# A change to a kernel

A Trainium2 kernel in Tile. Each change is traced through the code before it is run; then its result is given, and at the end why.

## The inputs

From the reference program:

~~~python
D_MODEL = 1024
BATCH = 1
SEQ = 512
DEPTH = 1
DEC_BATCH = 8
DEC_SEQ = 4
PAST_LEN = 4096
PAGE_SIZE = 128
MIX_WIDTH = D_MODEL
RET_WIDTH = MIX_WIDTH // 2
CONV_WIDTH = MIX_WIDTH - RET_WIDTH
RET_HEADS = 4
RET_DK = RET_WIDTH // RET_HEADS
RET_DV = RET_WIDTH // RET_HEADS
RET_CHUNK = 128
ROPE_BASE = 10000.0
CONV_K = 31
IN_WIDTH = 4 * RET_WIDTH + 2 * CONV_WIDTH
PEER_HEADS = 8
N_KEYS = 128
N_EXPERTS = N_KEYS * N_KEYS
PEER_DQ = 256
PEER_TOPK = 16
PEER_BLOCK = 128
ALPHA = (2.0 * DEPTH) ** 0.25
BETA = (8.0 * DEPTH) ** -0.25
LN_EPS = 1e-5
kernel_name = "hymba_retnet_conformer_peer_step"
_drawn_inputs = setup_inputs
def setup_inputs(seed: int = 0) -> dict:
    key = jax.random.key(seed)
    ks = jax.random.split(key, 24)
    def nrm(k, shape, scale):
        return jax.random.normal(k, shape, jnp.float32) * scale
    s_in = D_MODEL ** -0.5
    w_in = jnp.concatenate([
        nrm(ks[0], (DEPTH, D_MODEL, RET_WIDTH), s_in),
        nrm(ks[1], (DEPTH, D_MODEL, RET_WIDTH), s_in),
        nrm(ks[2], (DEPTH, D_MODEL, RET_WIDTH), s_in * BETA),
        nrm(ks[3], (DEPTH, D_MODEL, RET_WIDTH), s_in),
        nrm(ks[4], (DEPTH, D_MODEL, CONV_WIDTH), s_in),
        nrm(ks[5], (DEPTH, D_MODEL, CONV_WIDTH), s_in),
    ], axis=-1)
    return {
        "x_prompt": nrm(ks[6], (BATCH, SEQ, D_MODEL), 1.0),
        "x_sample": nrm(ks[7], (DEC_BATCH, DEC_SEQ, D_MODEL), 1.0),
        "state_retention": nrm(ks[8], (DEPTH, DEC_BATCH, RET_HEADS, RET_DK, RET_DV), 0.3),
        "cache_conv": nrm(ks[9], (DEPTH, DEC_BATCH, CONV_K - 1, CONV_WIDTH), 0.5),
        "w_in": w_in,
        "b_in": nrm(ks[10], (DEPTH, IN_WIDTH), 0.02),
        "dw_kernel": nrm(ks[11], (DEPTH, CONV_K, CONV_WIDTH), CONV_K ** -0.5),
        "dw_bias": nrm(ks[12], (DEPTH, CONV_WIDTH), 0.02),
        "conv_ln_g": 1.0 + nrm(ks[13], (DEPTH, CONV_WIDTH), 0.02),
        "conv_ln_b": nrm(ks[14], (DEPTH, CONV_WIDTH), 0.02),
        "w_out": nrm(ks[15], (DEPTH, MIX_WIDTH, D_MODEL), MIX_WIDTH ** -0.5 * BETA),
        "ln1_g": 1.0 + nrm(ks[16], (DEPTH, D_MODEL), 0.02),
        "ln1_b": nrm(ks[17], (DEPTH, D_MODEL), 0.02),
        "w_query": nrm(ks[18], (DEPTH, D_MODEL, PEER_HEADS * PEER_DQ), s_in),
        "sub_keys_1": nrm(ks[19], (DEPTH, PEER_HEADS, N_KEYS, PEER_DQ // 2), (PEER_DQ // 2) ** -0.5),
        "sub_keys_2": nrm(ks[20], (DEPTH, PEER_HEADS, N_KEYS, PEER_DQ // 2), (PEER_DQ // 2) ** -0.5),
        "peer_u": nrm(ks[21], (DEPTH, N_EXPERTS, D_MODEL), s_in),
        "peer_v": nrm(ks[22], (DEPTH, N_EXPERTS, D_MODEL), BETA * PEER_HEADS ** -0.5),
        "ln2_g": 1.0 + nrm(ks[23], (DEPTH, D_MODEL), 0.02),
        "ln2_b": nrm(jax.random.fold_in(key, 99), (DEPTH, D_MODEL), 0.02),
    }
def setup_inputs(seed=0):
    import zlib
    import numpy as np
    out = dict(_drawn_inputs(seed))
    spreads = {}
    factors = {'dw_bias': 4.716,
     'conv_ln_g': 18.189,
     'conv_ln_b': 35.664,
     'ln2_g': 23.428,
     'ln2_b': 23.394}
    for name, (base, spread) in spreads.items():
        noise = np.random.default_rng([zlib.crc32(name.encode()), seed]).standard_normal(out[name].shape)
        drawn = base * np.exp(spread * noise) if base else spread * noise
        out[name] = __import__('jax').numpy.asarray(drawn.astype(out[name].dtype))
    for name, factor in factors.items():
        out[name] = (out[name] * factor).astype(out[name].dtype)
    return out
~~~

## The kernel

This version passes the check below. Parts that the changes do not touch are left out, as marked.

~~~python
from contextlib import ExitStack
from itertools import chain
import numpy as np
import concourse.bass as bass
import concourse.tile as tile
from concourse import mybir
from concourse._compat import with_exitstack
F32 = mybir.dt.float32
F32R = mybir.dt.float32r
BF = mybir.dt.bfloat16
HF = mybir.dt.float16
I32 = mybir.dt.int32
U32 = mybir.dt.uint32
I16 = mybir.dt.int16
AF = mybir.ActivationFunctionType
OP = mybir.AluOpType
AX = mybir.AxisListType
PSUM = bass.MemoryType.PSUM
D = 1024
NP, NS = 512, 32
NT = NP + NS
SB, SQ = 8, 4
H, DH, C = 4, 128, 128
CW, CK = 512, 31
PH, NK, TK = 8, 128, 16
PAST = 4096
ALPHA = 2.0 ** 0.25
EPS = 1e-5
NR = NT - 128
NG2 = NS + 128
ND = NR - NG2
TB = 8
GS = 2.0 ** 13
KX = 48
UV = 4
FREE = 30
TB_AT = (30, 34, 56, 80)
SECOND = 34
TURN = (88, 94)
EG = (32, 20, 44, 32)
E0S = (0, 32, 52, 96)
ROWS = [(a, TK // (a + 1)) for a in range(TK)]
NCAND = sum(n for _, n in ROWS)
def _consts():
    f = np.float32
    parts = {}
    pos = np.concatenate([np.arange(128), PAST + np.tile(np.arange(SQ), SB), np.arange(128, NP)]).astype(f)
# ... lines 48 to 66 left out
    for n, v in (("kc_s", (DH ** -0.5) * np.exp((SQ - 1.0 - si)[:, None] * lg)),
# ... lines 68 to 71 left out
        parts[n] = z
    parts["ident"] = np.eye(128)
    parts["onesm"] = np.full((128, 128), 1.0 / CW)
    late = ("ident",)
    off, arr = {}, []
    for part in (0, 1):
# ... lines 78 to 85 left out
GAMMA = [1.0 - 2.0 ** (-5.0 - h) for h in range(H)]
@with_exitstack
def tile_step(ctx: ExitStack, tc: tile.TileContext, a, o):
    nc = tc.nc
    V, S, T, G = nc.vector, nc.scalar, nc.tensor, nc.gpsimd
    per = ctx.enter_context(tc.tile_pool(name="per", bufs=1))
    gp = ctx.enter_context(tc.tile_pool(name="gp", bufs=3))
    gw = ctx.enter_context(tc.tile_pool(name="gw", bufs=3))
    wps, right = ExitStack(), ExitStack()
    wp = wps.enter_context(tc.tile_pool(name="wp", bufs=4, side="right", reuse_waits="tile"))
    sel = [right.enter_context(tc.tile_pool(name="sel", bufs=2, side="right"))]
    dr = ctx.enter_context(tc.tile_pool(name="dr", bufs=1, space=bass.MemoryType.DRAM))
    front = ExitStack()
    gx = front.enter_context(tc.tile_pool(name="gx", bufs=1, reuse_waits="tile"))
    fe = front.enter_context(tc.tile_pool(name="fe", bufs=1, reuse_waits="tile"))
    wk = front.enter_context(tc.tile_pool(name="wk", bufs=2, reuse_waits="tile"))
    ps = front.enter_context(tc.tile_pool(name="ps", bufs=5, space=PSUM, reuse_waits="tile"))
    ps0 = front.enter_context(tc.tile_pool(name="ps0", bufs=3, space=PSUM, reuse_waits="tile"))
    banks = [ps0]
    turn = [0]
    def mmps():
        turn[0] += 1
        return banks[turn[0] % len(banks)].tile([128, 512], F32, name="mm")
    xt_v = a["xT"]
    lead2 = gp.tile([128, 2048], F32, name="g")
    xT0 = lead2[:, 0:8 * 160].rearrange("p (k t) -> p k t", k=8)
    cst = [fe.tile([128, CONST.shape[1]], F32, name="cst"), per.tile([128, CONST2.shape[1]], F32, name="cst2")]
    def cc(n):
        part, c, w = COFF[n]
        return cst[part][:, c:c + w]
    cols = per.tile([128, 24 + 12 + 4 * CK], F32, name="cols")
    b_col = cols[:, 0:24]
    dwb, cg_g, cg_b = cols[:, 24:28], cols[:, 28:32], cols[:, 32:36]
    dw = cols[:, 36:].rearrange("p (m k) -> p m k", m=4)
    def load_w(view, c0, places=(), after=None):
        ws = []
        for q in range(2):
            w = wp.tile([128, 8, 256], F32, name="w") if not places or places[q] is None else places[q]
            load = nc.sync.dma_start(w, view[c0 // 256 + q])
            if after is not None:
                behind(load, after)
            ws.append(w)
        return ws
    def load_win(blk):
        return load_w(a["w_in"], blk * 512)
    blk = fe.tile([128, 8 * (NR - NS) + 8 * NR], F32, name="blk")
    kept = [blk[:, j * 2048:(j + 1) * 2048].rearrange("p (k e) -> p k e", k=8) for j in range(3)]
    W0 = {5: kept[0:2]}
    lo, hi = slice(0, 4), slice(4, 8)
    nc.scalar.dma_start(xT0[:, lo], xt_v[:, lo, 0:160])
    nc.sync.dma_start(kept[0][:, 0:2], a["w_in"][10, :, 0:2])
    nc.sync.dma_start(xT0[:, hi], xt_v[:, hi, 0:160])
    nc.sync.dma_start(kept[0][:, 2:8], a["w_in"][10, :, 2:8])
    nc.scalar.dma_start(cols, a["cols"])
    nc.sync.dma_start(kept[1], a["w_in"][11])
    def bc_row(name, src, n, pool=per, q=nc.scalar, after=None):
        t = pool.tile([128, n], F32, name=name)
        load = q.dma_start(t, bass.AP(tensor=src.tensor, offset=src.offset, ap=[[0, 128], [1, n]]))
        if after is not None:
            (await_ if q is nc.gpsimd else behind)(load, after)
        return t
    ident, onesm = cc("ident"), cc("onesm")
    def behind(ins, other):
        tc.add_manual_dep(ins.ins, other.ins.name, mybir.DependencyInfo(
            mybir.DependencyClass.NoSync, mybir.DependencyReason.DATA), reason="order")
    def await_(ins, other):
        tc.add_manual_dep(ins.ins, other.ins.name, mybir.DependencyInfo(
            mybir.DependencyClass.Sync, mybir.DependencyReason.DATA), reason="order")
    def small(name, shape, dt=F32, bufs=2):
        return wk.tile(shape, dt, name=name, bufs=bufs)
    iot = per.tile([128, NK, 2], HF, name="iot")
    G.iota(iot, pattern=[[1, NK], [0, 2]], base=0, channel_multiplier=0, allow_small_or_imprecise_dtypes=True)
    row = per.tile([128, NK], BF, name="row")
    G.iota(row, pattern=[[1, NK]], base=0, channel_multiplier=0, allow_small_or_imprecise_dtypes=True)
    mhalf = per.tile([128, 1], F32, name="mhalf")
    G.memset(mhalf, -0.5)
    eps_c = per.tile([128, 1], F32, name="eps_c")
    G.memset(eps_c, EPS)
    def rsqrt(dst, var):
        G.tensor_scalar(dst, var, EPS, None, op0=OP.add)
        G.tensor_tensor(dst, dst, mhalf[:dst.shape[0]].to_broadcast(list(dst.shape)), op=OP.pow)
    def pick(name, shape, dt=F32, bufs=2):
        return sel[0].tile(shape, dt, name=name, bufs=bufs if len(sel) < 2 else 1)
    u_p = fe.tile([128, 4, CK - 1 + NP], F32, name="u_p")
    G.memset(u_p[:, :, 0:CK - 1], 0.0)
    u_s = fe.tile([128, 4, SB, CK - 1 + SQ], F32, name="u_s")
    Rst = fe.tile([128, H, DH], F32, name="Rst")
    def project(w, m, xT, c0, n):
        p = mmps()
        for k in range(8):
            T.matmul(p[:, :n], w[m // 2][:, k, (m % 2) * 128:(m % 2 + 1) * 128], xT[:, k, c0:c0 + n],
                     start=(k == 0), stop=(k == 7))
        return p[:, :n]
    def rope(w, blk, xT, n, col0, outs):
        for h in range(H):
            p = project(w, h, xT, 0, n)
            b = b_col[:, blk * 4 + h:blk * 4 + h + 1]
            B = small("ropeB", [128, 416], bufs=1)[:, :n]
            for to, of in ((slice(0, 64), slice(64, 128)), (slice(64, 128), slice(0, 64))):
                ins = S.activation(B[to], p[of], AF.Identity, bias=b[of])
            for c0, c1, dst in outs:
                V.scalar_tensor_tensor(dst[:, h], p[:, c0:c1], b, cc("cos")[:, col0 + c0:col0 + c1], op0=OP.add,
                                       op1=OP.mult)
            V.tensor_mul(B, B, cc("sin")[:, col0:col0 + n])
            for c0, c1, dst in outs:
                V.tensor_add(dst[:, h], dst[:, h], B[:, c0:c1])
        return ins
    def glu(wcg, wca, xT, n, p0, s0=None, ms=range(4)):
        first = None
        for m in ms:
            p = project(wcg, m, xT, 0, n)
            sg = small("sg", [128, 416], bufs=1)
            ins = S.activation(sg[:, :n], p, AF.Sigmoid, bias=b_col[:, 20 + m:21 + m])
            first = first or ins
            p = project(wca, m, xT, 0, n)
            bca = b_col[:, 16 + m:17 + m]
            L = n if s0 is None else s0
            V.scalar_tensor_tensor(u_p[:, m, CK - 1 + p0:CK - 1 + p0 + L], p[:, 0:L], bca, sg[:, 0:L],
                                   op0=OP.add, op1=OP.mult)
            if s0 is not None:
                c = slice(s0, s0 + NS)
                V.scalar_tensor_tensor(u_s[:, m, :, CK - 1:], p[:, c].rearrange("p (b i) -> p b i", b=SB), bca,
                                       sg[:, c].rearrange("p (b i) -> p b i", b=SB), op0=OP.add, op1=OP.mult)
        return first
    def silu_gate(w, xT, n, outs, table):
        for m in range(4):
            p = project(w, m, xT, 0, n)
            b = b_col[:, 12 + m:13 + m]
            if table:
                for c0, c1, dst in outs:
                    S.activation(dst[:, m], p[:, c0:c1], AF.Silu, bias=b)
                continue
            sg = small("sg", [128, 416], bufs=1)
            S.activation(sg[:, :n], p, AF.Sigmoid, bias=b)
            for c0, c1, dst in outs:
                V.scalar_tensor_tensor(dst[:, m], p[:, c0:c1], b, sg[:, c0:c1], op0=OP.add, op1=OP.mult)
    def conv(y, L, p0, on_v=4):
        for m in range(on_v, 4):
            p = mmps()
            for k in range(CK):
                if k % 4 == 0:
                    dg = small("dg", [128, 4, 128])
                S.activation(dg[:, k % 4], ident, AF.Copy, scale=dw[:, m, k:k + 1])
                T.matmul(p[:, :L], dg[:, k % 4], u_p[:, m, p0 + k:p0 + k + L], start=(k == 0), stop=(k == CK - 1))
                if k % 4 == 3:
                    yield
            S.activation(y[:, m], p[:, :L], AF.Identity, bias=dwb[:, m:m + 1])
        for m in range(on_v):
            S.activation(y[:, m], u_p[:, m, p0:p0 + L], AF.Identity, bias=dwb[:, m:m + 1], scale=dw[:, m, 0:1])
            for k in range(1, CK):
                V.scalar_tensor_tensor(y[:, m], u_p[:, m, p0 + k:p0 + k + L], dw[:, m, k:k + 1], y[:, m],
                                       op0=OP.mult, op1=OP.add)
    def conv_s(y, after):
        yp = y.rearrange("p m (b i) -> p m b i", b=SB)
        for k in range(CK):
            w = dw[:, :, k].unsqueeze(2).unsqueeze(3).to_broadcast([128, 4, SB, SQ])
            if k == 0:
                behind(G.tensor_tensor(yp, u_s[:, :, :, 0:SQ], w, op=OP.mult), after)
                G.tensor_tensor(y, y, dwb.unsqueeze(2).to_broadcast([128, 4, NS]), op=OP.add)
                continue
            t = small("tap_s", [128, 4, SB, SQ], bufs=1)
            G.tensor_tensor(t, u_s[:, :, :, k:k + SQ], w, op=OP.mult)
            G.tensor_add(yp, yp, t)
    def conv_norm(y, n):
        pm = mmps()
        for m in range(4):
            T.matmul(pm[:, :n], onesm, y[:, m, :n], start=(m == 0), stop=(m == 3))
        pv = mmps()
        for m in range(4):
            V.tensor_sub(y[:, m, :n], y[:, m, :n], pm[:, :n])
            sq = small("sg", [128, 416], bufs=1)
            S.activation(sq[:, :n], y[:, m, :n], AF.Square)
            T.matmul(pv[:, :n], onesm, sq[:, :n], start=(m == 0), stop=(m == 3))
        rs = small("ropeB", [128, 416], bufs=1)
        S.activation(rs[:, :n], pv[:, :n], AF.Sqrt, bias=eps_c)
        V.reciprocal(rs[:, :n], rs[:, :n])
        for m in range(4):
            last = V.tensor_mul(y[:, m, :n], y[:, m, :n], rs[:, :n])
            S.activation(y[:, m, :n], y[:, m, :n], AF.Silu, bias=cg_b[:, m:m + 1], scale=cg_g[:, m:m + 1])
        return last
    bv, steps = [None], {}
    def project_v(w, xT, c0, n, v=None, after=None):
        p = mmps()
        for q in range(2):
            for k in range(8):
                mm = T.matmul(p[:n, q * 256:(q + 1) * 256], xT[:, k, c0:c0 + n], w[q][:, k, :], start=(k == 0),
                              stop=(k == 7))
                if after is not None:
                    behind(mm, after)
        if v is None:
            v = fe.tile([128, 512], F32, name="v", bufs=4)
        V.tensor_add(v[:n], p[:n], bv[0][:n])
        return v
    def head_norm(po, n, kind):
        st = small("hst", [128, H, 6])
        mv = small("hmv", [128, H, 2])
        for h in range(H):
            V.bn_stats(st[:n, h], po[:n, h * DH:(h + 1) * DH])
            V.bn_aggr(mv[:n, h], st[:n, h])
        rs = small("hrs", [128, H])
        V.tensor_mul(rs[:n], mv[:n, :, 1], cc("gq2_" + kind)[:n])
        rsqrt(rs[:n], rs[:n])
        V.tensor_mul(rs[:n], rs[:n], cc("gq_" + kind)[:n])
        nb = small("hnb", [128, H])
        steps[kind] = V.scalar_tensor_tensor(nb[:n], mv[:n, :, 0], -1.0, rs[:n], op0=OP.mult, op1=OP.mult)
        on = small("on", [128, 512])
        for h in range(H):
            S.activation(on[:n, h * DH:(h + 1) * DH], po[:n, h * DH:(h + 1) * DH], AF.Identity,
                         bias=nb[:n, h:h + 1], scale=rs[:n, h:h + 1])
        return on
    def gate_heads(on, n, gT, c0):
        pt = mmps().rearrange("p (h t) -> p h t", h=H)
        for h in range(H):
            T.transpose(pt[:, h, :n], on[:n, h * DH:(h + 1) * DH], ident[:n, :n])
        V.tensor_mul(gT[:, :, c0:c0 + n], gT[:, :, c0:c0 + n], pt[:, :, :n])
    def k_tokens(kT, c0, n, kind):
        pt = mmps()
        kt = small("ktok", [128, 512], bufs=1)
        for h in range(H):
            T.transpose(pt[:n, h * DH:(h + 1) * DH], kT[:, h, c0:c0 + n], ident)
        for h in range(H):
            S.activation(kt[:n, h * DH:(h + 1) * DH], pt[:n, h * DH:(h + 1) * DH], AF.Copy,
                         scale=cc("kc_" + kind)[:n, h:h + 1])
        return kt
    def scores(qT, kT, c0):
        pa = mmps()
        for h in range(H):
            T.matmul(pa[:, h * 128:(h + 1) * 128], kT[:, h, c0:c0 + C], qT[:, h, c0:c0 + C], start=True, stop=True)
        sc = small("sc", [128, 512])
        V.tensor_mul(sc, pa, cc("mask_p"))
        return sc
    def attend(chunk, sc, qT, v, c0):
        po = mmps()
        for h in range(H):
            hs = slice(h * DH, (h + 1) * DH)
            T.matmul(po[:, hs], sc[:, h * 128:(h + 1) * 128], v[:, hs], start=True, stop=(chunk == 0))
            if chunk:
                T.matmul(po[:, hs], qT[:, h, c0:c0 + C], Rst[:, h], start=False, stop=True)
        return po
    def advance(chunk, kt, v):
# ... lines 326 to 329 left out
        if chunk == 0:
            S.activation(Rst.rearrange("p h d -> p (h d)"), pk, AF.Copy)
        else:
            for h in range(H):
# ... lines 334 to 337 left out
    def load_states(b, r0, q=nc.scalar):
        return q.dma_start(r0, a["state_retention"][0, b:b + 2].rearrange("b h d e -> d b h e"))
    def retain_s(qT, kT, v, gT):
        n = NS
        pa = mmps()
        for h in range(H):
            T.matmul(pa[:n, h * n:(h + 1) * n], kT[:, h, 0:n], qT[:, h, 0:n], start=True, stop=True)
        yield
        sc = small("sc", [128, 512])
        V.tensor_mul(sc[:n, :H * n], pa[:n, :H * n], cc("mask_s")[:n])
        kt = k_tokens(kT, 0, n, "s")
        po = mmps()
        for h in range(H):
            T.matmul(po[:, h * n:(h + 1) * n], v[:n, h * DH:(h + 1) * DH], sc[:n, h * n:(h + 1) * n],
                     start=(h == 0), stop=False, skip_group_check=True)
        yield
        room = keys_or_scratch()
        for b, place in ((0, states), (6, states6), (2, room[:, 0:D]), (4, room[:, D:])):
            r0 = place.rearrange("p (b h e) -> p b h e", b=2, h=H)
            vx = [small("on", [128, 512]) for _ in range(2)]
            for j in range(2):
                S.activation(vx[j][:n], v[:n], AF.Copy, scale=cc("blk")[:n, b + j:b + j + 1])
            if b in (2, 4):
                load_states(b, r0, nc.sync)
            for h in range(H):
                for j in range(2):
                    cs = h * n + (b + j) * SQ
                    T.matmul(po[:, cs:cs + SQ], r0[:, j, h], qT[:, h, (b + j) * SQ:(b + j + 1) * SQ],
                             start=False, stop=(h == H - 1 and b + j == 5), skip_group_check=True)
                if h % 2:
                    yield
            for h in range(H):
                pk = mmps()[:, 0:256]
                for j in range(2):
                    T.matmul(pk[:, j * DH:(j + 1) * DH], kt[:n, h * DH:(h + 1) * DH], vx[j][:n, h * DH:(h + 1) * DH],
                             start=True, stop=True)
                V.scalar_tensor_tensor(r0[:, :, h], r0[:, :, h], float(GAMMA[h] ** SQ),
                                       pk.rearrange("p (b e) -> p b e", b=2), op0=OP.mult, op1=OP.add)
                if h % 2:
                    yield
            nc.sync.dma_start(o[4][0, b:b + 2].rearrange("b h d e -> d b h e"), r0)
        oT = small("oT", [128, 128], bufs=1)
        S.activation(oT[:, :H * n], po[:, :H * n], AF.Copy)
        pt = mmps()
        for h in range(H):
            T.transpose(pt[:n, h * DH:(h + 1) * DH], oT[:, h * n:(h + 1) * n], ident)
        on = head_norm(pt, n, "s")
        gate_heads(on, n, gT, 0)
    def caches():
        p = mmps()
        for m in range(4):
            T.transpose(p[:CK - 1, m * 128:(m + 1) * 128], u_p[:, m, NP:NP + CK - 1], ident)
        t = small("on", [128, 512])
        S.activation(t[:CK - 1], p[:CK - 1], AF.Copy)
        nc.sync.dma_start(o[3][0, 0], t[:CK - 1])
        un = small("oT", [128, 128], bufs=1)
        V.tensor_copy(un[:, :4 * NS].rearrange("p (m b i) -> p m b i", m=4, b=SB), u_s[:, :, :, CK - 1:])
        p = mmps()
        for m in range(4):
            T.transpose(p[:NS, m * 128:(m + 1) * 128], un[:, m * NS:(m + 1) * NS], ident)
        t = small("on", [128, 512])
        S.activation(t[:NS], p[:NS], AF.Copy)
        for b in range(SB):
            nc.sync.dma_start(o[5][0, b, CK - 1 - SQ:], t[b * SQ:(b + 1) * SQ])
        behind(nc.sync.dma_start(o[5][0, :, 0:CK - 1 - SQ], a["cache_conv"][0, :, SQ:]), lastk)
    def layer_norm(t, n, g, b, src=None, table=False):
        st = gw.tile([128, 2, 6], F32, name="lst", bufs=3)
        mv = gw.tile([128, 2], F32, name="lmv", bufs=3)
# ... lines 406 to 409 left out
        rs = gw.tile([128, 1], F32, name="lrs", bufs=3)
        if table:
            S.activation(rs[:n], mv[:n, 1:2], AF.Sqrt, bias=eps_c[:n])
        else:
            rsqrt(rs[:n], mv[:n, 1:2])
# ... lines 415 to 422 left out
    def residual(bank, xT, blocks, c0):
        for j, k in enumerate(blocks):
            T.matmul(bank[:, j * 128:(j + 1) * 128], xT[:, k, c0:c0 + 128], scaled, start=(j == 0), stop=False,
                     skip_group_check=True)
# ... lines 427 to 439 left out
    def mix_norm(x1, n, x1T, c0, src=None):
        layer_norm(x1, n, ln1[0], ln1[1], src)
        for q in range(2):
            pt = mmps().rearrange("p (k t) -> p k t", k=4)
            for k in range(4):
                last = T.transpose(pt[:, k, :n], x1[:n, (q * 4 + k) * 128:(q * 4 + k + 1) * 128], ident[:n, :n])
            S.activation(x1T[:, q * 4:q * 4 + 4, c0:c0 + n], pt[:, :, :n], AF.Copy)
        return last
    def keys_or_scratch():
        return sel[0].tile([128, 2 * D], F32, name="keys", bufs=1)
    keys = []
    def load_keys(q=nc.scalar, after=None, pool=None):
        room = pool.tile([128, 2 * D], F32, name="keys") if pool else keys_or_scratch()
        keys[:] = [room.rearrange("p (h s k) -> p h s k", h=PH, s=2)]
        load = q.dma_start(keys[0], a["keysT"])
        if after is not None:
            await_(load, after)
    def top16(dst, idx, s, w):
        first = V.max(dst[:, 0:8], s)
        V.max_index(idx[:, 0:8], dst[:, 0:8], s)
        V.match_replace(s, dst[:, 0:8], s, -3.0e38)
        V.max(dst[:, 8:16], s)
        V.max_index(idx[:, 8:16], dst[:, 8:16], s)
        return first
    def key_scores(heads, sb, p0=0):
        p = mmps()
        w = heads[0][1](0).shape[1]
        for b, (h, q_of) in enumerate(heads):
            for s in range(2):
                T.matmul(p[p0 + b * w:p0 + (b + 1) * w, s * NK:(s + 1) * NK], q_of(s), keys[0][:, h, s], start=True,
                         stop=True)
        S.activation(sb.rearrange("p s k -> p (s k)"), p[p0:p0 + len(heads) * w, :2 * NK], AF.Copy)
    def retrieve(score_of, hs, n, E, gate, e0, later=None):
        nh = len(hs)
        vf = pick("vf", [128, 2, nh, 2, TK])
        vv, fi = vf[:, 0], vf[:, 1]
# ... lines 476 to 519 left out
    def fresh(q_of):
        def score_of(h):
            sb = pick("score", [128, 2, NK])
            key_scores([(h, lambda s: q_of(h, s))], sb)
            return sb
        return score_of
    gx2, fence, held, marks, dots, listed = [], [], {}, [], [], []
    def hold(k, ins):
        held[k] = ins
    def gather(x1, idx, gate, acc, slots):
        late = len(slots) == 128 and x1 is not x1_0
        for k in slots:
            if x1 is x1_0:
# ... lines 533 to 537 left out
            t = pool.tile([128, 2 * D], F32, name="g")
            at = step(k) if late else -1
            while at >= len(marks):
                yield
            fetch = G.indirect_dma_start(out=t, out_offset=None, in_=a["uv"],
                                         in_offset=bass.IndirectOffsetOnAxis(ap=idx[:, k:k + 1], axis=0))
            if late:
                tc.add_manual_dep(fetch.ins, marks[at].ins.name, mybir.DependencyInfo(
                    mybir.DependencyClass.Sync, mybir.DependencyReason.DATA), reason="pace")
            act = gw.tile([128, 2], F32, name="act")
# ... lines 548 to 557 left out
            wgt = gw.tile([128, 1], F32, name="wgt")
            S.activation(act[:, 1:2], act[:, 0:1], AF.Gelu)
            S.activation(wgt, act[:, 1:2], AF.Copy, scale=gate[:, k:k + 1])
            v = t[:, D:]
            if k == slots[0]:
                S.activation(acc, v, AF.Copy, scale=wgt)
            else:
                V.scalar_tensor_tensor(acc, v, wgt, acc, op0=OP.mult, op1=OP.add)
            yield
    def finish(x1, f, n, dsts, t, table=False, q=nc.sync):
        for h in range(2):
            c = slice(h * 512, (h + 1) * 512)
            V.scalar_tensor_tensor(t[:n, c], x1[:n, c], ALPHA, f[h][:n], op0=OP.mult, op1=OP.add)
        layer_norm(t, n, ln2[0], ln2[1], table=table)
        for p0, p1, dst in dsts:
            q.dma_start(dst, t[p0:p1])
    def run(*gens):
        live = list(gens)
        while live:
            for g in list(live):
                for _ in range(g[1]):
                    if next(g[0], "end") == "end":
                        live.remove(g)
                        break
    x1_0 = per.tile([128, D], F32, name="x1_0")
    x1_dram = dr.tile([NG2, D], F32, name="x1_dram")
    E0 = per.tile([128, PH, TK], F32, name="E0")
    GT0 = per.tile([128, PH, TK], F32, name="GT0")
    I0 = per.tile([128, PH * TK], I32, name="I0")
    acc0 = per.tile([128, D], F32, name="acc")
    GSP = {"s": (32, 4), "b": (128, 1)}
    Eg, GTg, Ig = {}, {}, {}
    for g, (w_, r_) in GSP.items():
        Eg[g] = per.tile([128, PH // r_, TK], F32, name=f"E{g}")
        GTg[g] = per.tile([128, PH // r_, TK], F32, name=f"GT{g}")
        Ig[g] = per.tile([128, PH // r_ * TK], I32, name=f"I{g}")
    e1T = per.tile([128, ND], F32, name="e1T")
    e1H = per.tile([128, ND], HF, name="e1H")
    e2T = per.tile([128, ND], HF, name="e2T")
    gtT = per.tile([128, 2, ND], HF, name="gtT")
    n = NR
    lead = gp.tile([128, 4, 4, 128], F32, name="g")
    y0, q0, k0, g0 = (lead[:, q] for q in range(4))
    qT, kT, gT, y = (blk[:, c0:c0 + 4 * w].rearrange("p (h t) -> p h t", h=4) for c0, w in (
        (0, n - NS), (4 * (n - NS), n - NS), (8 * (n - NS), n), (8 * (n - NS) + 4 * n, n)))
    s_ = slice(0, NS)
    samples = fe.tile([128, 4, 4, NS], F32, name="samples")
    yS, qS, kS, gS = (samples[:, q] for q in range(4))
    both = lambda d0, d: [(0, 128, d0), (128, 160, d)]
    banks[:] = [ps, ps, ps0, ps, ps0, ps, ps, ps0]
    W0[4] = load_win(4)
    nc.sync.dma_start(cst[0], a["consts"])
    W0[2] = load_w(a["w_in"], 2 * 512, [t.rearrange("p (k e) -> p k e", k=8) for t in (
        gx.tile([128, 2 * D], F32, name="g"), per.tile([128, 8 * n], F32, name="x1T")[:, 0:2 * D])])
    gated = glu(W0[5], W0[4], xT0, 160, 0, 128)
    bv[0] = bc_row("b_v", a["b_in"][:, 1024:1536], 512, fe, after=gated)
    for m in range(4):
        await_(nc.gpsimd.dma_start(u_s[:, m, :, 0:CK - 1], a["cacheT"][m * 128:(m + 1) * 128]), gated)
    for _ in conv(y0, 128, 0):
        pass
    behind(nc.scalar.dma_start(cst[1], a["consts2"]), gated)
    w = W0[2]
    v0 = project_v(w, xT0, 0, 128, lead2[:, 1280:1792])
    lastq = rope(load_win(0), 0, xT0, 160, 0, both(q0, qS))
    lastk = rope(load_win(1), 1, xT0, 160, 0, both(k0, kS))
    silu_gate(load_win(3), xT0, 160, both(g0, gS), True)
    normed = conv_norm(y0, 128)
    sc = scores(q0, k0, 0)
    po = attend(0, sc, q0, v0, 0)
    on = head_norm(po, C, "p")
    gate_heads(on, C, g0, 0)
    ln1 = [bc_row("lng", a["ln1_g"], D, q=nc.gpsimd, after=lastq), bc_row("lnb", a["ln1_b"], D, q=nc.gpsimd, after=lastq)]
    load_keys(nc.gpsimd, lastq)
    wo = load_w(a["w_out"], 0) + load_w(a["w_out"], 512, [kept[2], None], lastq)
    x1T0 = gp.tile([128, 8, 128], F32, name="g")
    xr = fe.tile([128, D], F32, name="xr0")
    await_(nc.gpsimd.dma_start(xr, a["x"][0:128]), lastq)
    pm, last = mix_mm(128, g0, y0, 0, wo)
    vs = [project_v(W0[2], xT0, 128, NS, after=last)]
    for q in range(2):
        c = slice(q * 512, (q + 1) * 512)
        V.scalar_tensor_tensor(x1_0[:, c], xr[:, c], ALPHA, pm[q], op0=OP.mult, op1=OP.add)
    scaled = per.tile([128, 128], F32, name="scaled")
    S.activation(scaled, ident, AF.Copy, scale=ALPHA)
    mix_norm(x1_0, 128, x1T0, 0, [x1_0[:, 0:512], x1_0[:, 512:]])
    g0_gates = GT0.rearrange("p h k -> p (h k)")
    advance(0, k_tokens(k0, 0, C, "p"), v0)
    states = fe.tile([128, D], F32, name="states")
    states6 = fe.tile([128, D], F32, name="xr0")
    for b, place in ((0, states), (6, states6)):
        behind(load_states(b, place.rearrange("p (b h e) -> p b h e", b=2, h=H)), lastk)
    xT = per.tile([128, 8, n], F32, name="x1T")
    nc.scalar.dma_start(xT[:, :, NS:], xt_v[:, :, 160:])
    x1T, xT = xT, xT[:, :, NS:]
    banks[:] = [ps0]
    led = []
    for h0 in range(0, PH, 2):
        w = load_w(a["w_query"], h0 * 256)
        qq = small("qe", [128, 4, 128], bufs=1)
        for hs in ([h0], [h0 + 1]) if h0 == 0 else ([h0, h0 + 1],):
            for h in hs:
                for s in range(2):
                    m = (h - h0) * 2 + s
                    S.activation(qq[:, m], project(w, m, x1T0, 0, 128), AF.Copy)
            retrieve(fresh(lambda h, s: qq[:, (h - h0) * 2 + s]), hs, 128, E0, GT0, hs[0],
                     led and (lambda ins: behind(ins, led[0])))
            ss = slice(hs[0] * TK, (hs[-1] + 1) * TK)
            c = V.tensor_copy(I0[:, ss], E0.rearrange("p h k -> p (h k)")[:, ss])
            led = led or [c]
    conv_s(yS, normed)
    def woven(large, small_):
        for _ in large:
            banks[:] = [ps0]
            next(small_, None)
            banks[:] = [ps]
        banks[:] = [ps0]
        for _ in small_:
            pass
    def glu_units():
        for m in range(4):
            glu(W0[5], wca, xT, n - NS, 128, ms=[m])
            yield
    banks[:] = [ps]
    r = slice(NS, n)
    wca = load_win(4)
    woven(chain(glu_units(), conv(y[:, :, r], n - NS, 128, 2)), retain_s(qS, kS, vs[0], gS))
    banks[:] = [ps]
    w = load_win(2)
    vs += [project_v(w, xT, 128 * c, 128) for c in range(3)]
    rope(load_win(0), 0, xT, n - NS, 160, [(0, n - NS, qT)])
    rope(load_win(1), 1, xT, n - NS, 160, [(0, n - NS, kT)])
    wg = load_win(3)
    S.activation(y[:, :, s_], yS, AF.Copy)
    hold(47, conv_norm(y, n))
    banks[:] = [ps0]
    ons = {}
    def before(c):
        c0 = C * (c - 1)
        return scores(qT, kT, c0), k_tokens(kT, c0, C, "p")
    def retain(c, sc, kt):
        c0 = C * (c - 1)
        po = attend(c, sc, qT, vs[c], c0)
        advance(c, kt, vs[c])
        ons[c] = head_norm(po, C, "p")
    retain(1, *before(1))
    retain(2, *before(2))
    hold(48, steps["p"])
    banks[:] = [ps]
    silu_gate(wg, xT, n - NS, [(0, n - NS, gT[:, :, r])], False)
    wo = load_w(a["w_out"], 0) + load_w(a["w_out"], 512)
    S.activation(gT[:, :, s_], gS, AF.Copy)
    banks[:] = [ps, ps, ps0, ps, ps0, ps, ps, ps0]
    xrs, pms, room = {}, {}, keys_or_scratch()
    def mix_a(c0, m, place):
        xrs[c0] = fe.tile([128, D], F32, name="xr0") if place is None else room[:, place * D:(place + 1) * D]
        if c0:
            pms[c0], _ = mix_mm(m, gT, y, c0, wo, x1T)
            return
        x1, pms[c0] = xrs[c0], None
        nc.scalar.dma_start(x1[:m], a["x"][128:128 + m])
        pm, _ = mix_mm(m, gT, y, c0, wo)
        for q in range(2):
            c = slice(q * 512, (q + 1) * 512)
            V.scalar_tensor_tensor(x1[:m, c], x1[:m, c], ALPHA, pm[q][:m], op0=OP.mult, op1=OP.add)
    def mix_b(c0, m):
        mix_norm(xrs[c0], m, x1T, c0, pms[c0])
        if c0 < NG2:
            nc.sync.dma_start(x1_dram[c0:min(c0 + m, NG2)], xrs[c0][:min(m, NG2 - c0)])
    gate_heads(ons[1], C, gT, NS)
    third = before(3)
    caches()
    mix_a(0, NS, None)
    retain(3, *third)
    hold(52, steps["p"])
    gate_heads(ons[2], C, gT, NS + C)
    mix_a(NS, C, 0)
    gate_heads(ons[3], C, gT, NS + 2 * C)
    mix_b(0, NS)
    hold(54, steps["ln"])
    mix_a(NS + C, C, 1)
    mix_b(NS, C)
    hold(56, steps["ln"])
    mix_a(NS + 2 * C, C, None)
    mix_b(NS + C, C)
    hold(59, steps["ln"])
    mix_b(NS + 2 * C, C)
    hold(60, steps["ln"])
    gather0 = gather(x1_0, I0, g0_gates, acc0, range(PH * TK))
    for _ in range(KX):
        next(gather0)
    front.close()
    right.close()
    uvp = ctx.enter_context(tc.tile_pool(name="uvp", bufs=UV, reuse_waits="tile"))
    gap = ctx.enter_context(tc.tile_pool(name="gap", bufs=1, reuse_waits="tile"))
    GW = {2: gap.tile([128, EG[2], ND], F32, name="Ga")}
    bx = ctx.enter_context(tc.tile_pool(name="bx", bufs=1, reuse_waits="tile"))
    bsel = ctx.enter_context(tc.tile_pool(name="bsel", bufs=1))
    left = ExitStack()
    rp = left.enter_context(tc.tile_pool(name="rp", bufs=1, reuse_waits="tile"))
    sel[0] = left.enter_context(tc.tile_pool(name="sel", bufs=2))
    rk = left.enter_context(tc.tile_pool(name="rk", bufs=1, reuse_waits="tile"))
    leftp = ExitStack()
    pq = leftp.enter_context(tc.tile_pool(name="pq", bufs=4, space=PSUM, reuse_waits="tile"))
    psp = [leftp.enter_context(tc.tile_pool(name="psp", bufs=4, space=PSUM, reuse_waits="tile"))]
    banks[:] = [pq]
    ln2 = [bc_row("lng", a["ln2_g"], D), bc_row("lnb", a["ln2_b"], D)]
    def places(e, ne):
        g = max(i for i in range(4) if E0S[i] <= e)
        return GW[g][:, e - E0S[g]:e - E0S[g] + ne]
    def place(e):
        return places(e, 1)[:, 0]
    def scores_of(e, ne=1):
        sp = psp[0].tile([128, 2, ND], F32, name="sp")
        for i in range(ne):
            u = uvp.tile([128, D], F32, name="uv").rearrange("p (k e) -> p k e", k=8)
            nc.sync.dma_start(u, a["ut"][e + i])
            for k in range(8):
                mm = T.matmul(sp[:, i], u[:, k], x1T[:, k, NG2:], start=(k == 0), stop=(k == 7), skip_group_check=True)
        return (sp[:, 0:ne] if ne > 1 else sp[:, 0]), mm
    eg = rp.tile([128, 4, PH, TK], F32, name="eg")
    sb = bx.tile([128, 2 * D], F32, name="g").rearrange("p (h s k) -> p h s k", h=PH, s=2)
    ss_ = rp.tile([128, 2, 2, NK], F32, name="ss")
    qs = {}
    q_at = lambda c0, w: lambda h, s: qs[h // 2][:, h % 2 * 2 + s, c0:c0 + w]
    DG = ((0, 128), (128, ND - 128))
    qs[0] = rk.tile([128, 4, n], F32, name="qs", bufs=2)
    load_keys(pool=rk)
    for h0 in range(0, PH, 2):
        w = load_w(a["w_query"], h0 * 256)
        qs[h0 // 2] = qs[0] if h0 == 0 else rk.tile([128, 4, n], F32, name="qs", bufs=2)
        for m in range(4):
            S.activation(qs[h0 // 2][:, m], project(w, m, x1T, 0, n), AF.Copy)
        for h in (h0, h0 + 1):
            key_scores([(h, lambda s: q_at(NS, 128)(h, s))], sb[:, h])
        p0 = h0 % 4 * NS
        key_scores([(h, lambda s, h=h: q_at(0, NS)(h, s)) for h in (h0, h0 + 1)], ss_[p0:p0 + 2 * NS, h0 // 4], p0)
        if h0 % 4:
            for g, (c0, m) in enumerate(DG):
                retrieve(fresh(q_at(NG2 + c0, m)), range(h0 - 2, h0 + 2), m, eg[:, g], eg[:, 2 + g], h0 - 2)
    wps.close()
    def early_keys(e0, e1):
        for e in range(e0, e1, 2):
            sp, mm = scores_of(e, 2)
            S.activation(places(e, 2), sp, AF.Gelu)
        return mm
    turned = [early_keys(*x) for x in ((E0S[2], TURN[0]), TURN)]
    for g, (c0, m) in enumerate(DG):
        ef = eg[:m, g].rearrange("p h k -> p (h k)")
        ei = rp.tile([128, 128], I32, name="ei")[:m]
        V.tensor_copy(ei, ef)
        V.tensor_scalar(ei, ei, NK - 1, None, op0=OP.bitwise_and)
        e1 = rp.tile([128, 128], F32, name="e1")[:m]
        V.tensor_copy(e1, ei)
        e2 = rp.tile([128, 128], F32, name="e2")[:m]
# ... lines 812 to 814 left out
        for q, t in enumerate((e1, e2, eg[:m, 2 + g].rearrange("p h k -> p (h k)"))):
            mm = T.transpose(p[:, q, :m], t, ident[:m, :m])
            if q == 0:
                behind(mm, turned[g])
        gr = rp.tile([128, 128], F32, name="e2")[:, :m]
        S.activation(gr, p[:, 2, :m], AF.Copy, scale=GS)
        cs = slice(c0, c0 + m)
        S.activation(e1T[:, cs], p[:, 0, :m], AF.Copy, scale=-1.0)
        S.activation(e1H[:, cs], p[:, 0, :m], AF.Copy)
        S.activation(e2T[:, cs], p[:, 1, :m], AF.Copy)
        for q in range(2):
            V.tensor_copy(gtT[:, q, cs], gr)
            if q < 1:
                V.tensor_sub(gr, gr, gtT[:, q, cs])
    def topk_of(g, score_of, h0, nh, n, later=None):
        retrieve(score_of, range(h0, h0 + nh), n, Eg[g], GTg[g], h0, later)
        ss = slice(h0 * TK, (h0 + nh) * TK)
        V.tensor_copy(Ig[g][:, ss], Eg[g].rearrange("p h k -> p (h k)")[:, ss])
# ... lines 833 to 836 left out
    gb = gbs.enter_context(tc.tile_pool(name="gb", bufs=1, side="right", reuse_waits="tile"))
    GW[0] = gb.tile([128, EG[0], ND], F32, name="Gb")
    left.close()
    leftp.close()
    pdn = ctx.enter_context(tc.tile_pool(name="pdn", bufs=2, space=PSUM, reuse_waits="tile"))
    psp[:] = [pdn]
    sel[:] = [bsel, True]
    dw_ = ctx.enter_context(tc.tile_pool(name="dw_", bufs=3, reuse_waits="tile"))
    gc = ctx.enter_context(tc.tile_pool(name="gc", bufs=1, reuse_waits="tile"))
    pacc = ctx.enter_context(tc.tile_pool(name="pacc", bufs=1, space=PSUM, reuse_waits="tile"))
    pB = [[pacc.tile([128, 512], F32, name=f"pB{b}{q}") for q in range(2)] for b in range(2)]
# ... lines 848 to 850 left out
    GW[1] = gc.tile([128, EG[1], ND], F32, name="Gc")
    def pairs_of(x, t1):
        return x[:, t1:t1 + TB].rearrange("p (a b) -> p a b", b=2).unsqueeze(2)
    def build(bt, e0, ne, nt, ahead=False):
        def rows(t1):
            A = bt.tile([128, TB * NK], HF, name="A")
            if t1 // TB % 2:
                A = A.rearrange("p (a k b) -> p a k b", b=2, k=NK)
                V.tensor_tensor(A, iot.unsqueeze(1).to_broadcast([128, TB // 2, NK, 2]),
                                pairs_of(e1H, t1).to_broadcast([128, TB // 2, NK, 2]), op=OP.is_equal)
                A = [A[:, t // 2, :, t % 2] for t in range(TB)]
            else:
                A = A.rearrange("p (t k) -> p t k", t=TB)
                off = bt.tile([128, TB, NK], BF, name="off", bufs=1)
                for t in range(TB):
                    S.activation(off[:, t], row, AF.Abs, bias=e1T[:, t1 + t:t1 + t + 1])
                S.activation(A, off, AF.Relu, bias=1.0, scale=-1.0)
                A = [A[:, t] for t in range(TB)]
            M = bt.tile([128, TB // 2, ne, 2], HF, name="M", bufs=1)
            V.tensor_tensor(M, iot[:, e0:e0 + ne].unsqueeze(1).to_broadcast([128, TB // 2, ne, 2]),
                            pairs_of(e2T, t1).to_broadcast([128, TB // 2, ne, 2]), op=OP.is_equal)
            B = bt.tile([128, 2, TB // 2, ne, 2], HF, name="B")
# ... lines 873 to 878 left out
        for u in range(0, ND, unit):
            while len(ready) * TB < u + unit:
                ready.append(rows(len(ready) * TB))
            if ahead and u == 0:
                gate.append((yield))
            for t in range(u, u + unit):
                if t % nt == 0:
                    pt = pdn.tile([128, nt, ne], F32, name="mm")
                A, B = ready[t // TB]
# ... lines 888 to 892 left out
                if t % nt == nt - 1:
                    while ahead and len(ready) * TB < min(ND, u + 2 * unit):
                        ready.append(rows(len(ready) * TB))
                    yield pt, slice(t - nt + 1, t + 1), mm
    def s_stage(e, n=ND):
        (sp, mm), G_ = scores_of(e), place(e)
        W = dw_.tile([128, ND], F32, name="W")
        S.activation(W[:, :n], sp[:, :n], AF.Gelu)
        if n < ND:
            S.activation(G_[:, n:], sp[:, n:], AF.Gelu)
        V.tensor_mul(G_[:, :n], G_[:, :n], W[:, :n])
        return mm
    def first_keys():
        with tc.tile_pool(name="bt", bufs=2, reuse_waits="tile") as bt:
            done, units = 0, ND // 4
            for pt, ts, mm in build(bt, 0, E0S[3], 4):
# ... lines 909 to 911 left out
                for e0, e1 in zip(cuts, cuts[1:]):
# ... lines 913 to 915 left out
                    else:
                        S.activation(to(e0, e1), part(e0, e1), AF.Copy, scale=1.0 / GS)
                while done < E0S[2] * (ts.stop // 4) // units:
                    s_stage(done, ts.stop)
                    done += 1
        return last
    def last_keys():
        with tc.tile_pool(name="bt", bufs=2, reuse_waits="tile") as bt:
            b = build(bt, E0S[3], EG[3], 16, True)
            next(b)
            got = b.send((yield))
            while got:
                pt, ts, _ = got
                S.activation(GW[3][:, :, ts], pt.rearrange("p t e -> p e t"), AF.Copy, scale=1.0 / GS)
                yield
                got = next(b, None)
    def v_row(e):
        vt = uvp.tile([128, D], F32, name="uv")
        nc.sync.dma_start(vt, a["uv"][e * NK:(e + 1) * NK, D:])
        return vt
    def v_products(e, vt, b, qs=(0, 1)):
        W = place(e)
        return [T.matmul(pB[b][q], W[:, b * 128:(b + 1) * 128], vt[:, q * 512:(q + 1) * 512], start=False,
                         stop=(e == NK - 1), skip_group_check=True) for q in qs]
    def v_stage(e):
        vt = v_row(e)
        for b in range(2):
            mm = v_products(e, vt, b)[-1]
        marks.append(mm)
    def phases():
# ... lines 946 to 952 left out
        gd = ctx.enter_context(tc.tile_pool(name="gd", bufs=1, side="right", reuse_waits="tile"))
        GW[3] = gd.tile([128, EG[3], ND], F32, name="Gd")
# ... lines 955 to 982 left out
    def step(k):
        return k * 19 // 16
    def lists_b(i):
        if i not in listed:
            last = dots[-1]
            listed.append(i)
            topk_of("b", lambda h: sb[:, h], i * 2, 2, 128, lambda ins: behind(ins, last))
    def fetched():
        def room():
            return gp.tile([128, 2 * D], F32, name="g")[:, :D]
        finish(x1_0, [acc0[:, 0:512], acc0[:, 512:]], 128, [(0, 128, o[0][0, 0:128])], room())
        yield
        x1s = per.tile([128, D], F32, name="x1_0")
        for b in range(r_):
            nc.scalar.dma_start(x1s[b * w_:(b + 1) * w_], x1_dram[0:w_])
        ac = per.tile([128, D], F32, name="acc")
# ... lines 999 to 1003 left out
        for b in range(1, r_):
            S.activation(t[:w_], ac[b * w_:(b + 1) * w_], AF.Copy)
            V.tensor_add(ac[:w_], ac[:w_], t[:w_])
        finish(x1s, [ac[:, 0:512], ac[:, 512:]], NS, [(0, NS, o[1].rearrange("b i d -> (b i) d"))], t, False, nc.sync)
        yield
        x1b = per.tile([128, D], F32, name="x1_0")
        nc.scalar.dma_start(x1b, x1_dram[NS:NG2])
        ac = per.tile([128, D], F32, name="acc")
        for k, _ in enumerate(gather(x1b, Ig["b"], GTg["b"].rearrange("p h k -> p (h k)"), ac, range(128))):
            if len(dots) - 128 in TB_AT:
                lists_b(TB_AT.index(len(dots) - 128))
            yield
        finish(x1b, [ac[:, 0:512], ac[:, 512:]], 128, [(0, 128, o[0][0, 128:256])], room(), True, nc.scalar)
# ... lines 1017 to 1020 left out
    gx2.append(ctx.enter_context(tc.tile_pool(name="gx2", bufs=1, reuse_waits="tile")))
    run((phases(), 1), (fetched(), 1))
    for b in range(2):
        t = gp.tile([128, 2 * D], F32, name="g")[:, :D]
# ... lines 1025 to 1028 left out
_OUTS = [((1, 512, 1024), 'float32'), ((8, 4, 1024), 'float32'), ((1, 1, 4, 128, 128), 'float32'),
         ((1, 1, 30, 512), 'float32'), ((1, 8, 4, 128, 128), 'float32'), ((1, 8, 30, 512), 'float32')]
def layouts(inputs):
# ... lines 1032 to 1035 left out
    per_col += [i[n][0].reshape(4, 128).T for n in ("dw_bias", "conv_ln_g", "conv_ln_b")]
    per_col += [i["dw_kernel"][0].T.reshape(4, 128, CK).transpose(1, 0, 2).reshape(128, 4 * CK)]
    keys = np.stack([i["sub_keys_1"][0], i["sub_keys_2"][0]], 1)
    blocks = lambda w: w.reshape(8, 128, -1, 256).transpose(2, 1, 0, 3)
# ... lines 1040 to 1049 left out
def kernel(**inputs):
# ... lines 1051 to 1054 left out
    for name, v in layouts(inputs).items():
        arrays[f"in_{name}_dram"] = v
        args[name] = nc.dram_tensor(f"in_{name}_dram", v.shape, mybir.dt.from_np(v.dtype), kind="ExternalInput").ap()
    outs = []
    for n, (shape, dtype) in enumerate(_OUTS):
        dt = mybir.dt.from_np(np.dtype(dtype))
        outs.append(nc.dram_tensor(f"out_{n}_dram", shape, dt, kind="ExternalOutput").ap())
    with tile.TileContext(nc, schedule_with_timeline_sim=True) as tc:
        tile_step(tc, args, outs)
    r = _run(nc, [arrays], core_ids=[0])
    return tuple(r.results[0][f"out_{n}_dram"] for n in range(len(_OUTS)))
~~~

## The check

Each version is built for the chip and then run in the instruction-level simulator with its race detector on. The run must end, and the outputs must be finite and agree with the reference within bounds. A version can fail by a data race, a semaphore race, a deadlock, NaN or inf, wrong values, a read of memory that it has not written, or a refusal by the build. The simulator fills memory that was never written with NaN and refuses most reads of bytes that still belong to an earlier tile. Tile gives a tile its slot at its first write; tiles of one tag take their slots in the order in which the code first writes them, while other ready work may be reordered; a deadlock over slots is found when the kernel is built. The race detector takes semaphore waits and drains, with what follows from them, as order. Queue order serves between TensorE's matmuls and transposes, except in the row-tile case below; on another engine it does not order a compute instruction's write after an earlier compute instruction's read, whatever the distance. It also counts as data races, when nothing orders them, two engines on one PSUM bank and 32-partition quadrant, reads included; two matmuls from different row tiles of one tiling mode into one bank and quadrant; and two Pool instructions in which different Q7 cores both read or both write the same 16 partitions, the cores being counted from each operand's start partition. A wait on an engine's compute instruction covers its earlier compute instructions. Most reads of SBUF or PSUM bytes last written under another tensor's name are refused, padding included.

## Change 1, to the kernel above

~~~diff
--- before.py
+++ after.py
@@ -219,18 +219,23 @@
             S.activation(sg[:, :n], p, AF.Sigmoid, bias=b)
             for c0, c1, dst in outs:
                 V.scalar_tensor_tensor(dst[:, m], p[:, c0:c1], b, sg[:, c0:c1], op0=OP.add, op1=OP.mult)
-    def conv(y, L, p0, on_v=4):
-        for m in range(on_v, 4):
+    def conv(y, L, p0, on_v=4, on_g=()):
+        for m in on_g:
+            S.activation(y[:, m], u_p[:, m, p0:p0 + L], AF.Identity, bias=dwb[:, m:m + 1], scale=dw[:, m, 0:1])
+            for k in range(1, CK):
+                t = small("tap", [128, 384], bufs=2)
+                S.activation(t[:, :L], u_p[:, m, p0 + k:p0 + k + L], AF.Copy, scale=dw[:, m, k:k + 1])
+                G.tensor_add(y[:, m], y[:, m], t[:, :L])
+        for m in range(on_v + len(on_g), 4):
             p = mmps()
             for k in range(CK):
-                if k % 4 == 0:
-                    dg = small("dg", [128, 4, 128])
-                S.activation(dg[:, k % 4], ident, AF.Copy, scale=dw[:, m, k:k + 1])
-                T.matmul(p[:, :L], dg[:, k % 4], u_p[:, m, p0 + k:p0 + k + L], start=(k == 0), stop=(k == CK - 1))
+                dg = small("dg", [128, 128], bufs=2)
+                S.activation(dg, ident, AF.Copy, scale=dw[:, m, k:k + 1])
+                T.matmul(p[:, :L], dg, u_p[:, m, p0 + k:p0 + k + L], start=(k == 0), stop=(k == CK - 1))
                 if k % 4 == 3:
                     yield
             S.activation(y[:, m], p[:, :L], AF.Identity, bias=dwb[:, m:m + 1])
-        for m in range(on_v):
+        for m in range(len(on_g), len(on_g) + on_v):
             S.activation(y[:, m], u_p[:, m, p0:p0 + L], AF.Identity, bias=dwb[:, m:m + 1], scale=dw[:, m, 0:1])
             for k in range(1, CK):
                 V.scalar_tensor_tensor(y[:, m], u_p[:, m, p0 + k:p0 + k + L], dw[:, m, k:k + 1], y[:, m],
@@ -680,7 +685,7 @@
     banks[:] = [ps]
     r = slice(NS, n)
     wca = load_win(4)
-    woven(chain(glu_units(), conv(y[:, :, r], n - NS, 128, 2)), retain_s(qS, kS, vs[0], gS))
+    woven(chain(glu_units(), conv(y[:, :, r], n - NS, 128, 2, (0,))), retain_s(qS, kS, vs[0], gS))
     banks[:] = [ps]
     w = load_win(2)
     vs += [project_v(w, xT, 128 * c, 128) for c in range(3)]
~~~

### Trace

1. The hunks in order.
- The `conv` signature gains `on_g=()`.
- A new loop over `on_g` has ScalarE write `y[:, m]` and then, for 30 taps, a new tag `"tap"` ([128,384] F32, bufs=2, pool `wk`), which a Pool `tensor_add` folds into `y[:, m]`.
- The PE loop starts at `on_v + len(on_g)`. Its tag `"dg"` becomes one [128,128] tile per tap, bufs=2, instead of one [128,4,128] tile per four taps.
- The VectorE loop becomes `range(len(on_g), len(on_g) + on_v)`.
- The second call passes `(0,)`. The first call, `conv(y0, 128, 0)`, is not edited.

2. Does every channel block get written exactly once?
- First call: `on_v=4`, `on_g=()`. The Pool loop is empty, the PE range is (4,4) and is empty, and the VectorE range is (0,4), as before.
- Second call: Pool has m=0, PE has `range(3, 4)`, so m=3, and VectorE has `range(1, 3)`, so m=1 and 2. All four are written once each.
- The hard-coded start `len(on_g)` would be wrong for another `on_g`, but (0,) is a prefix.
- `conv` still contains `yield`, so it stays a generator in both calls.

3. Are the indices in range, and is `u_p` written before the new reads?
- L = n - NS = 416 - 32 = 384 and p0 = 128.
- Tap k=1 reads columns 129:513, k=15 reads 143:527, and k=30 reads 158:542. `u_p` has CK-1+NP = 542 columns.
- Columns 0:30 come from `G.memset(u_p[:, :, 0:CK - 1], 0.0)` and 30:158 from the first `glu`. Columns 158:542 come from `glu_units`, with p0=128 and length 384.
- `chain(glu_units(), conv(...))` enters `conv` only after the fourth m has been projected, so all writers precede the reads in the code and Tile sees the read-after-write.
- `t[:, :L]` is the entire 384-column tile, so no unwritten column of `tap` is read.

4. Is the Pool add legal?
- `G.tensor_add(y[:, m], y[:, m], t[:, :L])` has `y` in `blk` (an `fe` tile, SBUF) and `t` in `wk` (SBUF), both F32, both [128,384]. No PSUM operand occurs, and the Trainium skill's PSUM page forbids only that to GpSimd.
- The ACT op is `AF.Copy` with a [128,1] scale `dw[:, m, k:k + 1]`, the same form as the diagonal build. The seed uses `AF.Identity` with a bias column and a scale column, the form that the VectorE loop already has.

5. Is the Pool chain ordered?
- Add k=2 reads the `y[:, 0]` that add k=1 wrote. Every operand starts at partition 0, so core j handles partitions 16j to 16j+15 in both, and no two cores share a partition.
- Completion between the two adds is still a read-after-write on one tile, which Tile tracks and waits for. `conv_s` contains the same dependency in `G.tensor_add(yp, yp, t)`, but the argument rests on the tracked dependency.
- The first add follows the ScalarE seed across engines; that is tracked too.

6. Do `tap` slots rotate safely?
- Tap 1 takes slot 0 and tap 2 slot 1. Tap 3 needs slot 0 back, so ACT must await Pool's add of tap 1. A tile's release depends on all of its accessors, and that add is one.
- Tap 16 awaits add 14, and tap 30 awaits add 28.
- Could this be a cycle? Add 1 needs the seed and tap 1, both on ACT and earlier than tap 3. No add needs a later tap. The dependency runs one way.

7. Could Pool's other work block the adds?
- Earlier Pool work in the code includes `conv_s` and `rsqrt` from `head_norm`; lines of `retrieve` are partly left out. None of the printed ones needs the prompt `y`.
- Later Pool work includes the gather fetches, which take `"g"` slots, with `held[47]` set to the result of `conv_norm`. The deciding lines in `gather` are left out.
- The held instructions come after `conv_norm` in the code, and `conv_norm` comes after the adds. The adds depend on no gather, so a schedule that places each instruction after its dependencies has no cycle here.

8. Does the new `dg` hold up?
- k=0 uses slot 0, k=1 slot 1, and k=2 waits for matmul 0. For k=15 the wait is on matmul 13, and for k=30 on matmul 28.
- Each matmul needs only its own `dg` and the same open bank `p`. There is no need for three live tiles.
- `dg` is [128,128] with `ident` [128,128]: the stationary operand has K=128 and M=128, and the moving operand is 384 wide, which is 1536 B, under one 2 KiB bank.
- `start=(k == 0)` and `stop=(k == CK - 1)` are unchanged, and only this group occupies its bank.

9. Does the weave change anything?
- Yields of `large` were 4 + 2·7 = 18. They are now 4 + 7 = 11, from k=3,7,…,27 for m=3.
- `retain_s` yields 2 + 4·4 = 18 times. After 11 advances it stands in the third state pair, b=2, after h=1. The rest runs in the tail loop of `woven`.
- Is the bank list right there? `banks[:] = [ps0]` precedes that loop, so the `pk` tiles and `pt` still come from `ps0`.
- The conv's `p` is taken after `banks[:] = [ps]` is restored. It is one `ps` tile, read out before `large` ends.
- Within `ps0` the code order of first writes is the order within `retain_s` alone, because nothing in `large` draws from `ps0`. `on`, `sc`, `ktok` and `oT` have no user inside `conv`, so their order is also unaltered.

10. Does SBUF space suffice?
- `dg` was 2·4·128·4 = 4096 B per partition and is now 2·128·4 = 1024 B. `tap` adds 2·384·4 = 3072 B. The sum is 4096 B, so `wk` grows by nothing, with all sizes multiples of 128 B.

11. Could `y` clash with older contents of `blk`?
- The columns of `y` start at 8·384 + 4·416 = 4736 and run to 6400. `kept[2]` covers 4096:6144 and held `w_out` for the first `mix_mm`.
- Both are views of the one `blk` tile, so Pool's and ACT's writes are ordered after those matmuls through the access history. `W0[5]` lies in 0:4096 and is not touched.
- Readers of `y` afterwards include `conv_norm`'s matmuls and subtractions, which wait on Pool's last add. The `s_` columns 0:32 are disjoint from `r`.

12. Are values preserved?
- Block 0 is bias + w0·u and then each product added in fp32: the same sum, with the product rounded separately. Block 2 moves from an fp32 matmul to the VectorE chain, and block 3 stays on PE. The differences are at rounding level.
- A flipped near-tie in the top-16 is possible in principle, but nothing printed makes it likely.

13. Weighing: no step leaves a fault. The riskiest new access is ACT reusing a `tap` slot while Pool may still read it. The release that depends on every accessor of the tile closes it. A remainder of doubt lies in Pool's share of the unseen `gather` and `retrieve` lines. The forecast is that the version will pass.

Verdict before the run: it passes the check (chance of passing: 87 in 100).

### Result

The version passed the check.

## Why change 1 passed

A near version was refused by the build:

~~~text
ValueError: Not enough space for pool "wk" with 23.625 kb per partition, max_allocated=0 in MemoryType.SB. There was 21.6875 kb per partition left
  Pool allocated at kernel.py:101
  line 1069, in kernel: tile_step(tc, args, outs)
~~~

From that version to this one:

~~~diff
--- before.py
+++ after.py
@@ -230,8 +230,7 @@
             p = mmps()
             for k in range(CK):
-                if k % 4 == 0:
-                    dg = small("dg", [128, 4, 128])
-                S.activation(dg[:, k % 4], ident, AF.Copy, scale=dw[:, m, k:k + 1])
-                T.matmul(p[:, :L], dg[:, k % 4], u_p[:, m, p0 + k:p0 + k + L], start=(k == 0), stop=(k == CK - 1))
+                dg = small("dg", [128, 128], bufs=2)
+                S.activation(dg, ident, AF.Copy, scale=dw[:, m, k:k + 1])
+                T.matmul(p[:, :L], dg, u_p[:, m, p0 + k:p0 + k + L], start=(k == 0), stop=(k == CK - 1))
                 if k % 4 == 3:
                     yield
~~~

The tightest place is SBUF space in pool `wk`. The new tag `"tap"` ([128, 384] F32, `bufs=2`) costs 2·384·4 = 3072 B per partition. The line `dg = small("dg", [128, 128], bufs=2)` pays for it: the old `dg` took 2·4·128·4 = 4096 B and the new one takes 2·128·4 = 1024 B, which is 3072 B less.

The near version kept `small("dg", [128, 4, 128])` and was refused with `wk` at 23.625 kb against 21.6875 kb left. The displayed lines are the only difference between the two, so this version needs 23.625 − 3 = 20.625 kb and leaves 1.0625 kb. The rule comes from the message: a pool must fit in what is left of the partition.

The smaller `dg` stays correct because each tap's diagonal is used by one matmul only. With two slots, the build for k=2 waits until matmul 0 has released its tile.

The Pool chain holds because `G.tensor_add(y[:, m], y[:, m], t[:, :L])` has SBUF operands that start at partition 0, and Tile orders the read-after-write on `y` and the reuse of `tap`.

The trace in hindsight. Step 10 decided it: 4096 B for the old `dg` against 1024 + 3072 B now, so no growth. The refusal agrees: with the old `dg` beside `tap` the pool is 3 kb larger and does not fit. Step 10 showed no growth over the passing kernel without forming the pool's total, which was enough; the near run now gives the margin of 1.0625 kb. Step 7 rested partly on left-out lines of `gather` and `retrieve`, and step 11 on left-out lines of `mix_mm`. The pass settles for the build and the simulator the doubts about a deadlock through Pool's gathers and about a flipped near-tie in the top-16; a chip was not run.

To carry over. When a change adds a scratch tag to a nearly full pool and shrinks another in the same pool, add both in bytes times `bufs`, and check that the shrunken tile has no use spanning more slots than remain.
